# A change to a kernel

A Trainium2 kernel in Tile for eight cores. Each change is traced through the code before it is run; then its result is given, and at the end why.

## The inputs

From the reference program:

~~~python
D_MODEL = 1024
BATCH = 1
SEQ = 4096
DEPTH = 1
N_MEM = 256
D_MIX = D_MODEL
D_GLA = D_MIX // 2
GLA_HEADS = 4
GLA_DK = (D_GLA // 2) // GLA_HEADS
GLA_DV = D_GLA // GLA_HEADS
GLA_RANK = 16
GLA_NORMALIZER = 16.0
CHUNK = 64
D_POOL = D_MIX // 4
POOL_WINDOWS = (2, 4, 8, 16)
POOL_GROUP = D_POOL // len(POOL_WINDOWS)
D_MEM = D_MIX - D_GLA - D_POOL
MEM_HEADS = 4
MEM_DH = D_MEM // MEM_HEADS
EPS = 1e-6
SPLIT_SIZES = (
    GLA_HEADS * GLA_DK,
    GLA_HEADS * GLA_DK,
    D_GLA,
    GLA_RANK,
    D_GLA,
    D_POOL,
    D_POOL,
    D_MEM,
    D_MEM,
)
D_IN = int(sum(SPLIT_SIZES))
SPLIT_IDX = [int(i) for i in np.cumsum(SPLIT_SIZES)[:-1]]
kernel_name = "hybrid_gla_pool_memxattn_block"
_drawn_inputs = setup_float32
def setup_float32(seed: int = 0) -> dict:
    key = jax.random.key(0)
    ks = jax.random.split(key, 14)
    f = jnp.float32
    return {
        "x": jax.random.normal(ks[0], (BATCH, SEQ, D_MODEL), f),
        "mem": jax.random.normal(ks[1], (BATCH, N_MEM, D_MODEL), f),
        "norm_g": 1.0 + 0.02 * jax.random.normal(ks[2], (D_MODEL,), f),
        "w_in": jax.random.normal(ks[3], (D_MODEL, D_IN), f) * D_MODEL ** -0.5,
        "w_gk_up": jax.random.normal(ks[4], (GLA_RANK, GLA_HEADS * GLA_DK), f) * GLA_RANK ** -0.5,
        "b_gk": 0.01 * jax.random.normal(ks[5], (GLA_HEADS * GLA_DK,), f),
        "gla_norm_g": 1.0 + 0.02 * jax.random.normal(ks[6], (GLA_DV,), f),
        "pool_w": jax.random.normal(ks[7], (len(POOL_WINDOWS), POOL_GROUP, POOL_GROUP), f) * POOL_GROUP ** -0.5,
        "pool_scale": 1.0 + 0.02 * jax.random.normal(ks[8], (D_POOL,), f),
        "mem_norm_g": 1.0 + 0.02 * jax.random.normal(ks[9], (D_MODEL,), f),
        "w_mem_kv": jax.random.normal(ks[10], (D_MODEL, 2 * D_MEM), f) * D_MODEL ** -0.5,
        "w_out": jax.random.normal(ks[11], (D_MIX, D_MODEL), f) * D_MIX ** -0.5,
        "final_g": 1.0 + 0.02 * jax.random.normal(ks[12], (D_MODEL,), f),
    }
def setup_float32(seed=0):
    import zlib
    import numpy as np
    out = dict(_drawn_inputs(seed))
    spreads = {}
    factors = {'norm_g': 3.26,
     'b_gk': 52.401,
     'gla_norm_g': 194.51,
     'pool_scale': 110.64,
     'mem_norm_g': 63.144,
     'final_g': 24.219}
    for name, (base, spread) in spreads.items():
        noise = np.random.default_rng([zlib.crc32(name.encode()), seed]).standard_normal(out[name].shape)
        drawn = base * np.exp(spread * noise) if base else spread * noise
        out[name] = __import__('jax').numpy.asarray(drawn.astype(out[name].dtype))
    for name, factor in factors.items():
        out[name] = (out[name] * factor).astype(out[name].dtype)
    return out
def setup_inputs():
    return {k: jnp.asarray(v).astype(jnp.bfloat16) for k, v in setup_float32(0).items()}
~~~

## The kernel

This version passes the check below.

~~~python
import contextlib
import numpy as np
import ml_dtypes
import concourse.bass as bass
import concourse.libnrt as libnrt
from concourse import mybir
from concourse.libnrt import PhysicalAddress, get_dma_mask_from_physical
BF = mybir.dt.bfloat16
F32 = mybir.dt.float32
AF = mybir.ActivationFunctionType
OP = mybir.AluOpType
AX = mybir.AxisListType
ET = mybir.EngineType
NT = 4
KO = 8
EPS = 1e-6
WINDOWS = (2, 4, 8, 16)
GROUPS = [list(range(8))]
WARM = (10, 2, 2)
def input_shard_spec():
    rows = (None, ("core_a", "core_b", "hbm"), None)
    return {"x": rows, "mem": rows}
def _phys(arm, rank):
    return libnrt.logical_to_physical_core_id(
        arm.logical - arm.logical % 8 + rank, arm.node_id_4, trn_type="TRN2"
    )
def _mask(arm, src, dst):
    return get_dma_mask_from_physical(_phys(arm, src), _phys(arm, dst))
def _popc(m):
    return bin(m).count("1")
def _send(cc, arm, dst, src, sem, me, to):
    pa = PhysicalAddress.from_phys(_phys(arm, to), node_id=arm.node_id_4)
    cc.remote_dma(
        dst, src, remote_sem=sem, pid=pa.pnc, routing_id=pa.rid,
        dma_engine_mask=_mask(arm, me, to),
    )
def kernel(tc, ins, outs):
    with tc.manual_schedule(engines={ET.SP}):
        _body(tc, ins, outs)
def _body(tc, ins, outs):
    nc = tc.nc
    V, S, G, T = nc.vector, nc.scalar, nc.gpsimd, nc.tensor
    x = ins["x"].rearrange("b t d -> (b t) d")
    mem = ins["mem"].rearrange("b m d -> (b m) d")
    out = outs[0].rearrange("b t d -> (b t) d")
    w_in = ins["w_in"].rearrange("(ko p) n -> p ko n", p=128)
    w_kv = ins["w_mem_kv"].rearrange("(ko p) n -> p ko n", p=128)
    w_out = ins["w_out"].rearrange("(ko p) n -> p ko n", p=128)
    c_np = np.concatenate([np.eye(128), np.triu(np.ones((128, 128))), np.tile(np.eye(32), (4, 1))], axis=1)
    c_dram = nc.inline_tensor(c_np.astype(ml_dtypes.bfloat16), name="consts_bf")
    cnt = np.zeros((8, 128, 32), np.float32)
    for r in range(8):
        for pr in range(2):
            for half in range(2):
                w = WINDOWS[2 * pr + half]
                for t in range(16):
                    n = min(t + 1, w) if r == 0 else w
                    cnt[r, half * 64:(half + 1) * 64, pr * 16 + t] = 1.0 / n
    cnt_dram = nc.inline_tensor(cnt.reshape(8 * 128, 32), name="counts_f")
    winv = np.zeros((128, 2), np.float32)
    for pr in range(2):
        for half in range(2):
            winv[half * 64:(half + 1) * 64, pr] = 1.0 / WINDOWS[2 * pr + half]
    winv_dram = nc.inline_tensor(winv, name="winv_f")
    with contextlib.ExitStack() as st:
        cst = st.enter_context(tc.sbuf_pool(name="cst", bufs=1))
        wk = st.enter_context(tc.sbuf_pool(name="wk", bufs=2))
        early = contextlib.ExitStack()
        er = early.enter_context(tc.sbuf_pool(name="er", bufs=1))
        ps = st.enter_context(tc.psum_pool(name="ps", bufs=6))
        ptr = st.enter_context(tc.psum_pool(name="ptr", bufs=2))
        def mm():
            return ps.tile([128, 512], F32, name="mm", tag="mm")
        def tr():
            return ptr.tile([128, 1024], BF, name="tr", tag="tr")
        D = nc.sync.dma_start
        rowsA = er.tile([8, 128], BF, name="rowsA")
        S.dma_start(out=rowsA[:], in_=ins["norm_g"].rearrange("(k p) -> k p", p=128))
        S.preload_act_table_set("natural_log_exp_and_others")
        consts = cst.tile([128, 288], BF, name="consts")
        xs = [cst.tile([128, 1024], BF, name=f"x{t}") for t in range(NT)]
        wvl = er.tile([128, KO, 544], BF, name="wvl")
        D(out=xs[0][:], in_=x[0:128, :])
        D(out=consts[:], in_=c_dram[:, :])
        D(out=xs[1][:], in_=x[128:256, :])
        D(out=xs[2][:], in_=x[256:384, :])
        D(out=xs[3][:], in_=x[384:512, :])
        D(out=wvl[:, 0:4], in_=w_in[:, 0:4, 512:1056])
        D(out=wvl[:, 4:8], in_=w_in[:, 4:8, 512:1056])
        wz = er.tile([128, 512], BF, name="wz", tag="w1")
        V.memset(wz[:].bitcast(F32), 0.0)
        rowsB = er.tile([14, 128], BF, name="rowsB")
        V.memset(rowsB[:], 0.0)
        wup = er.tile([128, 256], BF, name="wup")
        V.memset(wup[:].bitcast(F32), 0.0)
        wpool = cst.tile([128, 2, 128], BF, name="wpool")
        V.memset(wpool[:].rearrange("p a b -> p (a b)").bitcast(F32), 0.0)
        for j in range(4):
            D(out=wup[32 * j:32 * j + 16, :], in_=ins["w_gk_up"][:, :])
        for o_, nm, n in ((0, "mem_norm_g", 8), (8, "b_gk", 2), (10, "pool_scale", 2), (12, "gla_norm_g", 1)):
            D(out=rowsB[o_:o_ + n, :], in_=ins[nm].rearrange("(k p) -> k p", p=128))
        mt = er.tile([32, 1024], BF, name="mt")
        D(out=mt[:], in_=mem[:, :])
        wqk = er.tile([128, KO, 512], BF, name="wqk")
        D(out=wqk[:], in_=w_in[:, :, 0:512])
        wkv = er.tile([128, KO, 512], BF, name="wkv")
        D(out=wkv[:], in_=w_kv[:, :, :])
        wu = er.tile([128, KO, 256], BF, name="wu")
        D(out=wu[:], in_=w_in[:, :, 1552:1808])
        wqm = cst.tile([128, KO, 512], BF, name="wqm")
        D(out=wqm[:], in_=w_in[:, :, 2064:2576])
        wg = cst.tile([128, KO, 512], BF, name="wg")
        D(out=wg[:], in_=w_in[:, :, 1040:1552])
        wgp = cst.tile([128, KO, 256], BF, name="wgp")
        D(out=wgp[:], in_=w_in[:, :, 1808:2064])
        for g in range(4):
            h = g % 2
            D(out=wpool[64 * h:64 * h + 64, g // 2, 64 * h:64 * h + 64], in_=ins["pool_w"][g])
        winv_t = cst.tile([128, 2], F32, name="winv")
        D(out=winv_t[:], in_=winv_dram[:, :])
        cnt_t = cst.tile([128, 2, 16], F32, name="cnt")
        pid = nc.sync.partition_id()
        D(out=cnt_t[:].rearrange("p a b -> p (a b)"), in_=cnt_dram[bass.ds(pid * 128, 128), :])
        wo = cst.tile([128, KO, 1024], BF, name="wo")
        D(out=wo[:, 4:8], in_=w_out[:, 4:8])
        D(out=wo[:, 0:4], in_=w_out[:, 0:4])
        fg = cst.tile([128, 1024], BF, name="fg")
        D(out=fg[:], in_=ins["final_g"][:].partition_broadcast(128))
        ident = consts[:, 0:128]
        stack = consts[:, 256:288]
        def zero(eng, ap):
            eng.memset(ap.bitcast(F32), 0.0)
        mhalf = cst.tile([128, 4], F32, name="mhalf")
        G.memset(mhalf[:], -0.5)
        ones = er.tile([128, 4, 128], BF, name="ones")
        G.memset(ones[:], 1.0)
        G.memset(ones[:, :, 0:1], 0.0)
        lland = cst.tile([128, 7, 260], BF, name="lland")
        zero(G, lland[:].rearrange("p a b -> p (a b)"))
        hland = cst.tile([128, 2, 16], BF, name="hland")
        zero(G, hland[:].rearrange("p a b -> p (a b)"))
        qpad = cst.tile([128, 2, 2, 512], BF, name="qpad")
        zero(G, qpad[:].rearrange("p a b c -> p (a b c)"))
        kpad = er.tile([128, 8, 384], BF, name="kpad")
        zero(V, kpad[:].rearrange("p a b -> p (a b)"))
        sT = [cst.tile([128, 4, 128], BF, name=f"sT{c}") for c in range(NT)]
        for c in range(NT):
            zero(V, sT[c][:].rearrange("p a b -> p (a b)"))
        kmpad = cst.tile([128, 2, 2, 256], BF, name="kmpad")
        vmpad = cst.tile([128, 4, 384], BF, name="vmpad")
        def warm(n):
            p = mm()
            for _ in range(n):
                T.matmul(p[:], wz[:, 0:128], wz[:], start=True, stop=True)
        warm(WARM[0])
        colsA_ps = tr()
        T.transpose(colsA_ps[:, 0:8], rowsA[:], ident[0:8, 0:8])
        cols = cst.tile([128, 8], F32, name="cols")
        V.tensor_copy(cols[:], colsA_ps[:, 0:8])
        def rstd_of(ss, n, tag):
            p = ss.shape[0]
            r = wk.tile([128, n], F32, name="rsr" + tag, tag="rsr" + tag, bufs=4)
            G.tensor_scalar(r[0:p], ss, EPS, None, OP.add)
            G.tensor_tensor(r[0:p], r[0:p], mhalf[0:p, 0:n], OP.pow)
            return r
        def norm(src, n):
            junk = wk.tile([128, 1024], BF, name="junk", tag="junk", bufs=1)
            ss = wk.tile([128, 1], F32, name="ssx", tag="ssx", bufs=4)
            S.activation(junk[0:n, :], src[:], AF.Square, scale=1.0 / 32.0, accum_out=ss[0:n])
            return rstd_of(ss[0:n], 1, "x")
        def normalised(src, r, n):
            xn = er.tile([128, 1024], BF, name="xn", tag="xn", bufs=2)
            V.tensor_scalar(xn[0:n, :], src[:], r[0:n], None, OP.mult)
            return xn
        def transposed(xn, n):
            p = tr()
            for k in range(KO):
                T.transpose(p[:, n * k:n * k + n], xn[0:n, 128 * k:128 * k + 128], ident[0:n, 0:n])
            return p
        def times_g(dst, p, n, g):
            V.tensor_tensor(dst, p[:, 0:KO * n].rearrange("p (k t) -> p k t", k=KO),
                            g.unsqueeze(2).to_broadcast([128, KO, n]), OP.mult)
        def feat(w, c0, n=512, t0=0):
            p = mm()
            for k in range(KO):
                T.matmul(p[:, 0:n], w[:, k, c0:c0 + 128], xT[:, k, t0:t0 + n], start=k == 0, stop=k == KO - 1)
            return p
        xT = cst.tile([128, KO, 512], BF, name="xT")
        v = [cst.tile([128, 512], BF, name=f"v{t}") for t in range(NT)]
        def v_proj(t):
            p = mm()
            for k in range(KO):
                T.matmul(p[:], xT[:, k, 128 * t:128 * t + 128], wvl[:, k, 0:512], start=k == 0, stop=k == KO - 1)
            S.copy(v[t][:], p[:])
        def x_out(t, p):
            times_g(xT[:, :, 128 * t:128 * t + 128], p, 128, cols[:])
        with tc.manual_schedule(engines={ET.Pool, ET.PE, ET.Activation}):
            r = [norm(xs[0], 128), norm(xs[1], 128)]
            xn = [normalised(xs[0], r[0], 128), normalised(xs[1], r[1], 128)]
            p0 = transposed(xn[0], 128)
            x_out(0, p0)
            warm(WARM[1])
            p1 = transposed(xn[1], 128)
            r += [norm(xs[2], 128), norm(xs[3], 128)]
            xn.append(normalised(xs[2], r[2], 128))
            x_out(1, p1)
            warm(WARM[2])
            p2 = transposed(xn[2], 128)
            v_proj(0)
            xn.append(normalised(xs[3], r[3], 128))
            x_out(2, p2)
            p3 = transposed(xn[3], 128)
            v_proj(1)
            x_out(3, p3)
        zero(G, kmpad[:].rearrange("p a b c -> p (a b c)"))
        zero(G, vmpad[:].rearrange("p a b -> p (a b)"))
        lr_ps = mm()
        for i in range(2):
            for j in range(4):
                T.matmul(lr_ps[32 * j:32 * j + 32, :], wvl[:, 4 * i + j, 512:544], xT[:, 4 * i + j, :],
                         start=i == 0, stop=i == 1, tile_position=(0, 32 * j))
        lr = er.tile([128, 512], BF, name="lr", tag="w1")
        V.tensor_copy(lr[:], lr_ps[:])
        colsB_ps = tr()
        T.transpose(colsB_ps[:, 0:14], rowsB[:], ident[0:14, 0:14])
        colsB = cst.tile([128, 13], F32, name="colsB")
        V.tensor_copy(colsB[:], colsB_ps[:, 0:13])
        half = cst.tile([128, 3], F32, name="half")
        V.tensor_scalar(half[:], colsB[:, 10:13], 0.5, None, OP.mult)
        v_proj(2)
        Eq, Ek, Em, El, zs = [], [], [], [], []
        Bt = cst.tile([128, 2], F32, name="Bt")
        sp, mn, cum = [], [], []
        for g in range(2):
            z = mm()
            T.matmul(z[:], wup[:, 128 * g:128 * g + 128], lr[:], start=True, stop=True)
            bg = colsB[:, 8 + g:9 + g]
            a = er.tile([128, 512], F32, name=f"gka{g}", tag=f"gka{g}")
            S.activation(a[:], z[:], AF.Abs, bias=bg)
            S.activation(a[:], a[:], AF.Exp, scale=-1.0)
            S.activation(a[:], a[:], AF.Ln, bias=1.0)
            m = er.tile([128, 512], F32, name="gkm", tag="gkm", bufs=2)
            V.tensor_scalar(m[:], z[:], bg, 0.0, OP.add, OP.min)
            sp.append(a)
            mn.append(m)
        tc.keep_in_program_order(S.preload_act_table_set("exp_and_others"))
        v_proj(3)
        rm = norm(mt, 32)
        mn_ = normalised(mt, rm, 32)
        pm = transposed(mn_, 32)
        mT = er.tile([128, KO, 32], BF, name="mT")
        for g in range(2):
            m = mn[g]
            V.tensor_tensor(m[:], m[:], sp[g][:], OP.subtract)
            cum = er.tile([128, 4, 128], F32, name="cum", tag="cum")
            V.tensor_tensor_scan(cum[:].rearrange("p c t -> p (c t)"), ones[:].rearrange("p c t -> p (c t)"),
                                 m[:], 0.0, OP.mult, OP.add)
            cc_ = m[:].rearrange("p (c t) -> p c t", c=NT)
            V.tensor_tensor(cc_, cum[:], cum[:, :, 63:64].to_broadcast([128, 4, 128]), OP.subtract)
            eq = cst.tile([128, 4, 128], F32, name=f"eq{g}")
            ek = er.tile([128, 4, 128], F32, name=f"ek{g}", tag=f"gka{g}")
            S.activation(ek[:], cc_, AF.Exp, scale=-1.0 / 16.0)
            S.activation(eq[:], cc_, AF.Exp, scale=1.0 / 16.0)
            em = cst.tile([128, 4], F32, name=f"em{g}")
            S.activation(em[:], cum[:, :, 63], AF.Exp, scale=1.0 / 16.0)
            V.reduce_sum(Bt[:, g:g + 1], cum[:, :, 127], axis=AX.X)
            Eq.append(eq); Ek.append(ek); Em.append(em)
            if g == 0:
                times_g(mT[:], pm, 32, colsB[:, 0:8])
        k_ps = [feat(wqk, 256)]
        kv_ps = mm()
        for i in range(2):
            for j in range(4):
                T.matmul(kv_ps[32 * j:32 * j + 32, :], mT[:, 4 * i + j, :], wkv[:, 4 * i + j, :],
                         start=i == 0, stop=i == 1, tile_position=(0, 32 * j))
        kvs = er.tile([128, 512], BF, name="kvs", tag="w1")
        S.copy(kvs[:], kv_ps[:])
        k_ps.append(feat(wqk, 384))
        kvT_ps = mm()
        for j in range(4):
            T.matmul(kvT_ps[:, 32 * j:32 * j + 32], kvs[:, 128 * j:128 * j + 128], stack, start=True, stop=True)
        kvT = cst.tile([128, 128], BF, name="kvT")
        S.copy(kvT[:], kvT_ps[:, 0:128])
        kvall = cst.tile([128, 8, 128], BF, name="kvall")
        with tc.collective(replica_groups=GROUPS, shared_outs=[kvall[:]], sems=1, stream="mem") as cc:
            cc.remote_dma_broadcast_einops(kvall[:], kvT[:], remote_sem=cc.sems[0], repeat="R p f -> S p R f")
            cc.wait_inc(cc.sems[0], 16, acquire=[kvall[:]])
        kd = [er.tile([128, 512], BF, name=f"kd{g}") for g in range(2)]
        for g in range(2):
            V.tensor_tensor(kd[g][:], k_ps[g][:], Ek[g][:].rearrange("p c t -> p (c t)"), OP.mult)
        for g in range(2):
            el = cst.tile([128, 4], F32, name=f"el{g}")
            V.tensor_tensor(el[:], Em[g][:], Eq[g][:, :, 127], OP.mult)
            El.append(el)
        uT = [cst.tile([128, 16 + 512], F32, name=f"uT{g}") for g in range(2)]
        hsend = cst.tile([128, 2, 16], BF, name="hsend")
        def u_proj(g):
            p = feat(wu, 128 * g)
            S.copy(uT[g][:, 16:528], p[:])
            V.tensor_copy(hsend[:, g, :], p[:, 496:512])
        u_proj(0)
        p = tr()
        for c in range(NT):
            for g in range(2):
                T.transpose(p[:, 128 * (2 * c + g):128 * (2 * c + g) + 128], kd[g][:, 128 * c:128 * c + 128], ident)
        for i in range(2):
            S.copy(kpad[:, 4 * i:4 * i + 4].rearrange("p a (h d) -> p a h d", h=2)[:, :, :, 0:64],
                   p[:, 512 * i:512 * i + 512].rearrange("p (a h d) -> p a h d", a=4, h=2))
        u_proj(1)
        A = [[None] * NT for _ in range(2)]
        for c in range(NT):
            s = mm()
            for g in range(2):
                for h in range(2):
                    T.matmul(s[:, 128 * g:128 * g + 128], kpad[:, 2 * c + g, 128 * h:128 * h + 128],
                             v[c][:, 128 * (2 * g + h):128 * (2 * g + h) + 128], start=h == 0, stop=h == 1)
                A[g][c] = cst.tile([128, 128], F32, name=f"A{g}{c}")
                S.activation(A[g][c][:], s[:, 128 * g:128 * g + 128], AF.Copy, scale=Eq[g][:, c, 127:128])
        lsend = cst.tile([128, 260], BF, name="lsend")
        V.tensor_copy(lsend[:, 256:258], Bt[:])
        V.tensor_tensor(lsend[:, 258:260], Bt[:], lsend[:, 256:258], OP.subtract)
        cur = [A[0][0], A[1][0]]
        for c in range(1, NT):
            for g in range(2):
                if c < NT - 1:
                    nxt = wk.tile([128, 128], F32, name="Ls", tag=f"Ls{g}")
                    dst = nxt[:]
                else:
                    dst = lsend[:, 128 * g:128 * g + 128]
                V.scalar_tensor_tensor(dst, cur[g][:], El[g][:, c:c + 1], A[g][c][:], OP.mult, OP.add)
                cur[g] = nxt
        with tc.collective(replica_groups=GROUPS, shared_outs=[lland[:], hland[:]], sems=2, stream="state") as cc:
            for arm in tc.SwitchCoreId([ET.Pool], n=128):
                rk = arm.logical % 8
                if rk == 7:
                    cc.wait_entry_barrier(synchronizes=[lland[:], hland[:]])
                if rk < 7:
                    _send(cc, arm, hland[:].rearrange("p a b -> p (a b)"), hsend[:].rearrange("p a b -> p (a b)"),
                          cc.sems[1], rk, rk + 1)
                for q in range(rk + 1, 8):
                    _send(cc, arm, lland[:, rk, :], lsend[:], cc.sems[0], rk, q)
                if rk > 0:
                    cc.wait_inc(cc.sems[0], sum(_popc(_mask(arm, q, rk)) for q in range(rk)), acquire=[lland[:]], expected_ns=3000)
                    cc.wait_inc(cc.sems[1], _popc(_mask(arm, rk - 1, rk)), acquire=[hland[:]], expected_ns=3000)
        tri = er.tile([128, 4, 128], mybir.dt.uint16, name="tri")
        for h in range(4):
            V.tensor_copy(tri[:, h, :], consts[:, 128:256])
        for g in range(2):
            p = feat(wqk, 128 * g)
            for h in range(2):
                hs = slice(64 * h, 64 * h + 64)
                V.scalar_tensor_tensor(qpad[hs, g, h, :], p[hs, :], 0.125,
                                       Eq[g][hs].rearrange("p c t -> p (c t)"), OP.mult, OP.mult)
        def scores(c):
            p = mm()
            for g in range(2):
                T.matmul(p[:, 256 * g:256 * g + 256], kd[g][:, 128 * c:128 * c + 128],
                         qpad[:, g, :, 128 * c:128 * c + 128], start=True, stop=True)
            V.copy_predicated(sT[c][:], tri[:], p[:].rearrange("p (h t) -> p h t", h=4))
        gate = [cst.tile([128, 8, 256], BF, name=f"gate{h}") for h in range(2)]
        mixT = [cst.tile([128, KO, 256], BF, name=f"mixT{h}") for h in range(2)]
        pooled = [cst.tile([128, 512], BF, name=f"pooled{pr}") for pr in range(2)]
        def gate_chunk(hf, i, w, c0):
            p = feat(w, c0, 256, 256 * hf)
            th = wk.tile([128, 256], F32, name="th", tag="th")
            S.activation(th[:], p[:, 0:256], AF.Tanh, scale=0.5)
            V.scalar_tensor_tensor(gate[hf][:, i, :], th[:], 1.0, p[:, 0:256], OP.add, OP.mult)
        GATES = [(wg, 0), (wg, 128), (wg, 256), (wg, 384), (wgp, 0), (wgp, 128), (wqm, 256), (wqm, 384)]
        def gates(hf, *idx):
            for i in idx:
                gate_chunk(hf, i, *GATES[i])
        qm = {}
        def q_mem(hf):
            for g in range(2):
                p = feat(wqm, 128 * g, 256, 256 * hf)
                qm[hf, g] = wk.tile([128, 256], BF, name="qm", tag=f"qm{g}")
                S.copy(qm[hf, g][:], p[:, 0:256])
        Pt = {}
        def att_scores(t):
            hf, lo = t // 2, 128 * (t % 2)
            sp = []
            mx = wk.tile([128, 4], F32, name="mx", tag="mx")
            for g in range(2):
                p = mm()
                T.matmul(p[:], qm[hf, g][:, lo:lo + 128], kmpad[:, g].rearrange("p h m -> p (h m)"), start=True, stop=True)
                V.reduce_max(mx[:, 2 * g:2 * g + 2], p[:].rearrange("p (h m) -> p h m", h=2), axis=AX.X)
                sp.append(p)
            nmx = wk.tile([128, 4], F32, name="nmx", tag="nmx")
            V.tensor_scalar(nmx[:], mx[:], -0.125, None, OP.mult)
            P = wk.tile([128, 4, 256], BF, name="P", tag="P")
            sm = wk.tile([128, 4], F32, name="sm", tag="sm")
            for h in range(4):
                S.activation(P[:, h, :], sp[h // 2][:, 256 * (h % 2):256 * (h % 2) + 256], AF.Exp,
                             bias=nmx[:, h:h + 1], scale=0.125, accum_out=sm[:, h:h + 1])
            rs = wk.tile([128, 4], F32, name="rs", tag="rs")
            V.reciprocal(rs[:], sm[:])
            for h in range(4):
                V.tensor_scalar(P[:, h, :], P[:, h, :], rs[:, h:h + 1], 0.5, OP.mult, OP.mult)
            Pt[t] = P
        PTt = {}
        def att_T(t):
            P = Pt[t]
            p = tr()
            for h in range(4):
                for mc in range(2):
                    T.transpose(p[:, 128 * (2 * h + mc):128 * (2 * h + mc) + 128], P[:, h, 128 * mc:128 * mc + 128], ident)
            PT = wk.tile([128, 8, 128], BF, name="PT", tag="PT")
            S.copy(PT[:].rearrange("p a t -> p (a t)"), p[:])
            PTt[t] = PT
        def att_out(t):
            hf, ls = t // 2, slice(128 * (t % 2), 128 * (t % 2) + 128)
            o = mm()
            for g in range(2):
                for i in range(4):
                    h, mc = i // 2, i % 2
                    T.matmul(o[:, 128 * g:128 * g + 128], vmpad[:, 2 * mc + g, 128 * h:128 * h + 128],
                             PTt[t][:, 2 * (2 * g + h) + mc, :], start=i == 0, stop=i == 3)
            V.tensor_tensor(mixT[hf][:, 6:8, ls], o[:, 0:256].rearrange("p (g t) -> p g t", g=2),
                            gate[hf][:, 6:8, ls], OP.mult)
        def mem_kv():
            for g in range(2):
                for h in range(2):
                    hs = slice(64 * h, 64 * h + 64)
                    V.tensor_copy(kmpad[hs, g, h, :].rearrange("p (r m) -> p r m", r=8), kvall[hs, :, 32 * g:32 * g + 32])
            vT_ = er.tile([128, 1024], BF, name="vT", tag="xn", bufs=2)
            vT = vT_[:, 0:512].rearrange("p (g m) -> p g m", g=2)
            V.tensor_copy(vT.rearrange("p g (r m) -> p g r m", r=8),
                          kvall[:, :, 64:128].rearrange("p r (g m) -> p g r m", g=2))
            p = tr()
            for mc in range(2):
                for g in range(2):
                    T.transpose(p[:, 128 * (2 * mc + g):128 * (2 * mc + g) + 128], vT[:, g, 128 * mc:128 * mc + 128], ident)
            S.copy(vmpad[:].rearrange("p a (h d) -> p a h d", h=2)[:, :, :, 0:64],
                   p[:, 0:512].rearrange("p (a h d) -> p a h d", a=4, h=2))
        def windows(pr):
            u = uT[pr]
            G.tensor_copy(u[:, 0:16], hland[:, pr, :])
            s2 = wk.tile([128, 1024], F32, name="s2", tag="yf")
            s4 = wk.tile([128, 1024], F32, name="s4", tag="yf")
            G.tensor_tensor(s2[:, 1:528], u[:, 1:528], u[:, 0:527], OP.add)
            if pr == 0:
                G.tensor_copy(s4[0:64, 16:528], s2[0:64, 16:528])
                G.tensor_tensor(s4[64:128, 16:528], s2[64:128, 16:528], s2[64:128, 14:526], OP.add)
            else:
                G.tensor_tensor(s4[:, 3:528], s2[:, 3:528], s2[:, 1:526], OP.add)
                G.tensor_tensor(s2[:, 7:528], s4[:, 7:528], s4[:, 3:524], OP.add)
                G.tensor_copy(s4[0:64, 16:528], s2[0:64, 16:528])
                G.tensor_tensor(s4[64:128, 16:528], s2[64:128, 16:528], s2[64:128, 8:520], OP.add)
            V.scalar_tensor_tensor(pooled[pr][:], s4[:, 16:528], winv_t[:, pr:pr + 1], u[:, 16:528], OP.mult, OP.subtract)
            tmp = wk.tile([128, 16], F32, name="ptmp", tag="ptmp")
            V.tensor_tensor(tmp[:], s4[:, 16:32], cnt_t[:, pr, :], OP.mult)
            V.tensor_tensor(pooled[pr][:, 0:16], tmp[:], u[:, 16:32], OP.subtract)
        def pool_out(hf):
            for pr in range(2):
                p = mm()
                T.matmul(p[:, 0:256], wpool[:, pr, :], pooled[pr][:, 256 * hf:256 * hf + 256], start=True, stop=True)
                V.scalar_tensor_tensor(mixT[hf][:, 4 + pr, :], p[:, 0:256], half[:, pr:pr + 1], gate[hf][:, 4 + pr, :],
                                       OP.mult, OP.mult)
        obs = {}
        def gla_o(t):
            ts_ = slice(128 * t, 128 * t + 128)
            o = mm()
            for h in range(4):
                g = h // 2
                hs = slice(128 * h, 128 * h + 128)
                T.matmul(o[:, hs], sT[t][:, h, :], v[t][:, hs], start=True, stop=False)
                T.matmul(o[:, hs], qpad[:, g, h % 2, ts_], Sp[g][t][:], start=False, stop=True)
            so = wk.tile([128, 4], F32, name="so", tag="so")
            junk = wk.tile([128, 1024], BF, name="junk", tag="junk", bufs=1)
            for h in range(4):
                S.activation(junk[:, 0:128], o[:, 128 * h:128 * h + 128], AF.Square, scale=128 ** -0.5, accum_out=so[:, h:h + 1])
            r = rstd_of(so[:], 4, "o")
            ob = wk.tile([128, 4, 128], BF, name="ob", tag="ob")
            V.tensor_tensor(ob[:], o[:].rearrange("p (h d) -> p h d", h=4), r[:].unsqueeze(2).to_broadcast([128, 4, 128]), OP.mult)
            obs[t] = ob
        def gla_T(t):
            hf, ls = t // 2, slice(128 * (t % 2), 128 * (t % 2) + 128)
            p = tr()
            for h in range(4):
                T.transpose(p[:, 128 * h:128 * h + 128], obs[t][:, h, :], ident)
            V.scalar_tensor_tensor(mixT[hf][:, 0:4, ls], p[:, 0:512].rearrange("p (h t) -> p h t", h=4), half[:, 2:3],
                                   gate[hf][:, 0:4, ls], OP.mult, OP.mult)
        out_v = out.rearrange("(r t p) d -> t r p d", t=NT, p=128)
        def finish(cc, t):
            hf, ls = t // 2, slice(128 * (t % 2), 128 * (t % 2) + 128)
            yf = wk.tile([128, 1024], F32, name="yf", tag="yf")
            junk = wk.tile([128, 1024], BF, name="junk", tag="junk", bufs=1)
            sy = wk.tile([128, 2], F32, name="sy", tag="sy")
            y = wk.tile([128, 1024], BF, name="y", tag="y", bufs=3)
            last = t == NT - 1
            yg = wk.tile([128, 1024], F32, name="yg", tag="yf") if last else None
            for n in range(2):
                ns = slice(512 * n, 512 * n + 512)
                p = mm()
                for i, k in enumerate((4, 5, 6, 7, 0, 1, 2, 3)):
                    T.matmul(p[:], mixT[hf][:, k, ls], wo[:, k, ns], start=i == 0, stop=i == KO - 1)
                V.tensor_tensor(yf[:, ns], p[:], xs[t][:, ns], OP.add)
                S.activation(junk[:, ns], yf[:, ns], AF.Square, scale=1.0 / 32.0, accum_out=sy[:, n:n + 1])
                if last:
                    V.tensor_tensor(yg[:, ns], yf[:, ns], fg[:, ns], OP.mult)
            a = wk.tile([128, 1], F32, name="rsay", tag="rsay")
            G.tensor_tensor(a[:], sy[:, 0:1], sy[:, 1:2], OP.add)
            r = rstd_of(a[:], 1, "z")
            if last:
                S.activation(y[:, 0:384], yg[:, 0:384], AF.Copy, scale=r[:])
                V.tensor_scalar(y[:, 384:1024], yg[:, 384:1024], r[:], None, OP.mult)
            else:
                V.scalar_tensor_tensor(y[:], yf[:], r[:], fg[:], OP.mult, OP.mult)
            for arm in tc.SwitchCoreId([ET.Pool, ET.SP], n=128):
                rk = arm.logical % 8
                if rk != 0:
                    _send(cc, arm, land[t][:, rk - 1, :], y[:], cc.sems[t], rk, 0)
                else:
                    if t == 0:
                        cc.wait_entry_barrier(synchronizes=[l[:] for l in land])
                    nc.sync.dma_start(out=out_v[t, 0], in_=y[:])
                    cc.wait_inc(cc.sems[t], sum(_popc(_mask(arm, q, 0)) for q in range(1, 8)), acquire=[land[t][:]])
                    for q in range(1, 8):
                        nc.sync.dma_start(out=out_v[t, q], in_=land[t][:, q - 1, :])
        Dr = cst.tile([128, 7, 2], F32, name="Dr")
        Sp = [[None] * NT for _ in range(2)]
        cur = [None, None]
        def horner(lo, hi):
            if lo == 0:
                V.tensor_tensor(Dr[:], lland[:, :, 256:258], lland[:, :, 258:260], OP.add)
                S.activation(Dr[:], Dr[:], AF.Exp, scale=1.0 / 16.0)
            for r in range(lo, hi):
                for g in range(2):
                    L = lland[:, r, 128 * g:128 * g + 128]
                    nxt = wk.tile([128, 128], F32, name="Sin", tag=f"Sin{g}")
                    if r == 0:
                        V.tensor_copy(nxt[:], L)
                    else:
                        V.scalar_tensor_tensor(nxt[:], cur[g][:], Dr[:, r, g:g + 1], L, OP.mult, OP.add)
                    cur[g] = nxt
        def chunk_states():
            for c in range(NT):
                for g in range(2):
                    Sp[g][c] = cst.tile([128, 128], BF, name=f"Sp{g}{c}")
                    S.activation(Sp[g][c][:], cur[g][:], AF.Copy, scale=Em[g][:, c:c + 1])
                    if c < NT - 1:
                        nxt = wk.tile([128, 128], F32, name="Sin", tag=f"Sin{g}")
                        V.scalar_tensor_tensor(nxt[:], cur[g][:], El[g][:, c:c + 1], A[g][c][:], OP.mult, OP.add)
                        cur[g] = nxt
        q_mem(0)
        gates(0, 6)
        scores(0)
        scores(1)
        mem_kv()
        gates(0, 7)
        att_scores(0)
        scores(2)
        scores(3)
        early.close()
        lp = st.enter_context(tc.sbuf_pool(name="lp", bufs=1, reuse_waits="tile"))
        land = [lp.tile([128, 7, 1024], BF, name=f"land{t}") for t in range(NT)]
        gates(0, 0)
        att_scores(1)
        horner(0, 7)
        gates(0, 1)
        att_T(0)
        chunk_states()
        gates(0, 2)
        windows(0)
        windows(1)
        att_out(0)
        att_T(1)
        gates(0, 3)
        att_out(1)
        gla_o(0)
        gates(0, 4)
        gla_o(1)
        gates(0, 5)
        pool_out(0)
        gla_T(0)
        q_mem(1)
        with tc.collective(replica_groups=GROUPS, shared_outs=[l[:] for l in land], sems=4, stream="out") as cc:
            finish(cc, 0)
            gla_T(1)
            att_scores(2)
            gates(1, 6)
            finish(cc, 1)
            gates(1, 7)
            att_scores(3)
            gates(1, 0)
            att_T(2)
            gates(1, 1)
            att_out(2)
            att_T(3)
            gates(1, 2)
            gla_o(2)
            att_out(3)
            gates(1, 3)
            gla_o(3)
            gates(1, 4, 5)
            pool_out(1)
            gla_T(2)
            finish(cc, 2)
            gla_T(3)
            finish(cc, 3)
~~~

## The check

Each version is built for the chip and then run in the instruction-level simulator with its race detector on. The run must end, and the outputs must be finite and agree with the reference within bounds. A version can fail by a data race, a semaphore race, a deadlock, NaN or inf, wrong values, a read of memory that it has not written, or a refusal by the build. The simulator fills memory that was never written with NaN and refuses most reads of bytes that still belong to an earlier tile. Tile gives a tile its slot at its first write; tiles of one tag take their slots in the order in which the code first writes them, while other ready work may be reordered; a deadlock over slots is found when the kernel is built.

## Change 1, to the kernel above

~~~diff
--- before.py
+++ after.py
@@ -48,20 +48,25 @@
     w_out = ins["w_out"].rearrange("(ko p) n -> p ko n", p=128)
     c_np = np.concatenate([np.eye(128), np.triu(np.ones((128, 128))), np.tile(np.eye(32), (4, 1))], axis=1)
     c_dram = nc.inline_tensor(c_np.astype(ml_dtypes.bfloat16), name="consts_bf")
-    cnt = np.zeros((8, 128, 32), np.float32)
-    for r in range(8):
-        for pr in range(2):
-            for half in range(2):
-                w = WINDOWS[2 * pr + half]
-                for t in range(16):
-                    n = min(t + 1, w) if r == 0 else w
-                    cnt[r, half * 64:(half + 1) * 64, pr * 16 + t] = 1.0 / n
-    cnt_dram = nc.inline_tensor(cnt.reshape(8 * 128, 32), name="counts_f")
-    winv = np.zeros((128, 2), np.float32)
-    for pr in range(2):
-        for half in range(2):
-            winv[half * 64:(half + 1) * 64, pr] = 1.0 / WINDOWS[2 * pr + half]
-    winv_dram = nc.inline_tensor(winv, name="winv_f")
+    def band(first):
+        b = np.zeros((128, 4, 128), np.float64)
+        for gi, w in enumerate(WINDOWS):
+            for t in range(128):
+                n = min(t + 1, w) if first else w
+                b[max(0, t - w + 1):t + 1, gi, t] = 1.0 / n
+                b[t, gi, t] -= 1.0
+        return b.reshape(128, 512)
+    corner = np.zeros((32, 4, 128), np.float64)
+    for gi, w in enumerate(WINDOWS):
+        for t in range(w - 1):
+            corner[32 + t - w + 1:, gi, t] = 1.0 / w
+    bfl = ml_dtypes.bfloat16
+    hi = band(True).astype(bfl)
+    lo = (band(True) - hi.astype(np.float64)).astype(bfl)[0:32]
+    b_dram = nc.inline_tensor(band(False).astype(bfl), name="band")
+    bc_dram = nc.inline_tensor(corner.reshape(32, 512).astype(bfl), name="corner")
+    b0_dram = nc.inline_tensor(np.concatenate([hi] + [band(False).astype(bfl)] * 7), name="band_first")
+    bl_dram = nc.inline_tensor(np.concatenate([lo] + [np.zeros_like(lo)] * 7), name="band_first_lo")
     with contextlib.ExitStack() as st:
         cst = st.enter_context(tc.sbuf_pool(name="cst", bufs=1))
         wk = st.enter_context(tc.sbuf_pool(name="wk", bufs=2))
@@ -116,11 +121,15 @@
         for g in range(4):
             h = g % 2
             D(out=wpool[64 * h:64 * h + 64, g // 2, 64 * h:64 * h + 64], in_=ins["pool_w"][g])
-        winv_t = cst.tile([128, 2], F32, name="winv")
-        D(out=winv_t[:], in_=winv_dram[:, :])
-        cnt_t = cst.tile([128, 2, 16], F32, name="cnt")
+        bm = cst.tile([128, 4, 128], BF, name="bm")
+        D(out=bm[:].rearrange("p a b -> p (a b)"), in_=b_dram[:, :])
+        bc = cst.tile([128, 4, 128], BF, name="bc")
+        D(out=bc[96:128].rearrange("p a b -> p (a b)"), in_=bc_dram[:, :])
+        b0 = cst.tile([128, 4, 128], BF, name="b0")
+        bl = cst.tile([32, 4, 128], BF, name="bl")
         pid = nc.sync.partition_id()
-        D(out=cnt_t[:].rearrange("p a b -> p (a b)"), in_=cnt_dram[bass.ds(pid * 128, 128), :])
+        D(out=b0[:].rearrange("p a b -> p (a b)"), in_=b0_dram[bass.ds(pid * 128, 128), :])
+        D(out=bl[:].rearrange("p a b -> p (a b)"), in_=bl_dram[bass.ds(pid * 32, 32), :])
         wo = cst.tile([128, KO, 1024], BF, name="wo")
         D(out=wo[:, 4:8], in_=w_out[:, 4:8])
         D(out=wo[:, 0:4], in_=w_out[:, 0:4])
@@ -137,8 +146,8 @@
         G.memset(ones[:, :, 0:1], 0.0)
         lland = cst.tile([128, 7, 260], BF, name="lland")
         zero(G, lland[:].rearrange("p a b -> p (a b)"))
-        hland = cst.tile([128, 2, 16], BF, name="hland")
-        zero(G, hland[:].rearrange("p a b -> p (a b)"))
+        hland = cst.tile([128, 256], BF, name="hland")
+        zero(G, hland[:])
         qpad = cst.tile([128, 2, 2, 512], BF, name="qpad")
         zero(G, qpad[:].rearrange("p a b c -> p (a b c)"))
         kpad = er.tile([128, 8, 384], BF, name="kpad")
@@ -147,7 +156,7 @@
         for c in range(NT):
             zero(V, sT[c][:].rearrange("p a b -> p (a b)"))
         kmpad = cst.tile([128, 2, 2, 256], BF, name="kmpad")
-        vmpad = cst.tile([128, 4, 384], BF, name="vmpad")
+        vm = cst.tile([128, 2, 256], BF, name="vm")
         def warm(n):
             p = mm()
             for _ in range(n):
@@ -213,7 +222,6 @@
             v_proj(1)
             x_out(3, p3)
         zero(G, kmpad[:].rearrange("p a b c -> p (a b c)"))
-        zero(G, vmpad[:].rearrange("p a b -> p (a b)"))
         lr_ps = mm()
         for i in range(2):
             for j in range(4):
@@ -292,13 +300,14 @@
             el = cst.tile([128, 4], F32, name=f"el{g}")
             V.tensor_tensor(el[:], Em[g][:], Eq[g][:, :, 127], OP.mult)
             El.append(el)
-        uT = [cst.tile([128, 16 + 512], F32, name=f"uT{g}") for g in range(2)]
-        hsend = cst.tile([128, 2, 16], BF, name="hsend")
-        def u_proj(g):
-            p = feat(wu, 128 * g)
-            S.copy(uT[g][:, 16:528], p[:])
-            V.tensor_copy(hsend[:, g, :], p[:, 496:512])
-        u_proj(0)
+        us = [cst.tile([128, 256], BF, name=f"us{t}") for t in range(NT)]
+        def u_proj(*tiles):
+            for t in tiles:
+                p = mm()
+                for k in range(KO):
+                    T.matmul(p[:, 0:256], xT[:, k, 128 * t:128 * t + 128], wu[:, k, :], start=k == 0, stop=k == KO - 1)
+                S.copy(us[t][:], p[:, 0:256])
+        u_proj(3, 0)
         p = tr()
         for c in range(NT):
             for g in range(2):
@@ -306,7 +315,7 @@
         for i in range(2):
             S.copy(kpad[:, 4 * i:4 * i + 4].rearrange("p a (h d) -> p a h d", h=2)[:, :, :, 0:64],
                    p[:, 512 * i:512 * i + 512].rearrange("p (a h d) -> p a h d", a=4, h=2))
-        u_proj(1)
+        u_proj(1, 2)
         A = [[None] * NT for _ in range(2)]
         for c in range(NT):
             s = mm()
@@ -335,13 +344,12 @@
                 if rk == 7:
                     cc.wait_entry_barrier(synchronizes=[lland[:], hland[:]])
                 if rk < 7:
-                    _send(cc, arm, hland[:].rearrange("p a b -> p (a b)"), hsend[:].rearrange("p a b -> p (a b)"),
-                          cc.sems[1], rk, rk + 1)
+                    _send(cc, arm, hland[96:128, :], us[NT - 1][96:128, :], cc.sems[1], rk, rk + 1)
                 for q in range(rk + 1, 8):
                     _send(cc, arm, lland[:, rk, :], lsend[:], cc.sems[0], rk, q)
                 if rk > 0:
-                    cc.wait_inc(cc.sems[0], sum(_popc(_mask(arm, q, rk)) for q in range(rk)), acquire=[lland[:]], expected_ns=3000)
-                    cc.wait_inc(cc.sems[1], _popc(_mask(arm, rk - 1, rk)), acquire=[hland[:]], expected_ns=3000)
+                    cc.wait_inc(cc.sems[0], sum(_popc(_mask(arm, q, rk)) for q in range(rk)), acquire=[lland[:]], expected_ns=6000)
+                    cc.wait_inc(cc.sems[1], _popc(_mask(arm, rk - 1, rk)), acquire=[hland[:]], expected_ns=6000)
         tri = er.tile([128, 4, 128], mybir.dt.uint16, name="tri")
         for h in range(4):
             V.tensor_copy(tri[:, h, :], consts[:, 128:256])
@@ -394,12 +402,10 @@
                              bias=nmx[:, h:h + 1], scale=0.125, accum_out=sm[:, h:h + 1])
             rs = wk.tile([128, 4], F32, name="rs", tag="rs")
             V.reciprocal(rs[:], sm[:])
-            for h in range(4):
-                V.tensor_scalar(P[:, h, :], P[:, h, :], rs[:, h:h + 1], 0.5, OP.mult, OP.mult)
-            Pt[t] = P
+            Pt[t] = P, rs
         PTt = {}
         def att_T(t):
-            P = Pt[t]
+            P = Pt[t][0]
             p = tr()
             for h in range(4):
                 for mc in range(2):
@@ -407,21 +413,29 @@
             PT = wk.tile([128, 8, 128], BF, name="PT", tag="PT")
             S.copy(PT[:].rearrange("p a t -> p (a t)"), p[:])
             PTt[t] = PT
+        ons = {}
         def att_out(t):
+            o = mm()
+            for h in range(4):
+                for mc in range(2):
+                    T.matmul(o[:, 64 * h:64 * h + 64], PTt[t][:, 2 * h + mc, :], vm[:, mc, 64 * h:64 * h + 64],
+                             start=mc == 0, stop=mc == 1)
+            on = wk.tile([128, 4, 64], BF, name="on", tag="on")
+            V.tensor_tensor(on[:], o[:, 0:256].rearrange("p (h d) -> p h d", h=4),
+                            Pt[t][1][:].unsqueeze(2).to_broadcast([128, 4, 64]), OP.mult)
+            ons[t] = on
+        def att_oT(t):
             hf, ls = t // 2, slice(128 * (t % 2), 128 * (t % 2) + 128)
-            o = mm()
-            for g in range(2):
-                for i in range(4):
-                    h, mc = i // 2, i % 2
-                    T.matmul(o[:, 128 * g:128 * g + 128], vmpad[:, 2 * mc + g, 128 * h:128 * h + 128],
-                             PTt[t][:, 2 * (2 * g + h) + mc, :], start=i == 0, stop=i == 3)
-            V.tensor_tensor(mixT[hf][:, 6:8, ls], o[:, 0:256].rearrange("p (g t) -> p g t", g=2),
-                            gate[hf][:, 6:8, ls], OP.mult)
+            p = tr()
+            for g in range(2):
+                T.transpose(p[:, 128 * g:128 * g + 128], ons[t][:, 2 * g:2 * g + 2, :].rearrange("p h d -> p (h d)"), ident)
+            V.scalar_tensor_tensor(mixT[hf][:, 6:8, ls], p[:, 0:256].rearrange("p (g t) -> p g t", g=2), 0.5,
+                                   gate[hf][:, 6:8, ls], OP.mult, OP.mult)
         def mem_kv():
             for g in range(2):
                 for h in range(2):
                     hs = slice(64 * h, 64 * h + 64)
-                    V.tensor_copy(kmpad[hs, g, h, :].rearrange("p (r m) -> p r m", r=8), kvall[hs, :, 32 * g:32 * g + 32])
+                    S.copy(kmpad[hs, g, h, :].rearrange("p (r m) -> p r m", r=8), kvall[hs, :, 32 * g:32 * g + 32])
             vT_ = er.tile([128, 1024], BF, name="vT", tag="xn", bufs=2)
             vT = vT_[:, 0:512].rearrange("p (g m) -> p g m", g=2)
             V.tensor_copy(vT.rearrange("p g (r m) -> p g r m", r=8),
@@ -430,26 +444,26 @@
             for mc in range(2):
                 for g in range(2):
                     T.transpose(p[:, 128 * (2 * mc + g):128 * (2 * mc + g) + 128], vT[:, g, 128 * mc:128 * mc + 128], ident)
-            S.copy(vmpad[:].rearrange("p a (h d) -> p a h d", h=2)[:, :, :, 0:64],
-                   p[:, 0:512].rearrange("p (a h d) -> p a h d", a=4, h=2))
+            S.copy(vm[:].rearrange("p a f -> p (a f)"), p[:, 0:512])
         def windows(pr):
-            u = uT[pr]
-            G.tensor_copy(u[:, 0:16], hland[:, pr, :])
-            s2 = wk.tile([128, 1024], F32, name="s2", tag="yf")
-            s4 = wk.tile([128, 1024], F32, name="s4", tag="yf")
-            G.tensor_tensor(s2[:, 1:528], u[:, 1:528], u[:, 0:527], OP.add)
-            if pr == 0:
-                G.tensor_copy(s4[0:64, 16:528], s2[0:64, 16:528])
-                G.tensor_tensor(s4[64:128, 16:528], s2[64:128, 16:528], s2[64:128, 14:526], OP.add)
-            else:
-                G.tensor_tensor(s4[:, 3:528], s2[:, 3:528], s2[:, 1:526], OP.add)
-                G.tensor_tensor(s2[:, 7:528], s4[:, 7:528], s4[:, 3:524], OP.add)
-                G.tensor_copy(s4[0:64, 16:528], s2[0:64, 16:528])
-                G.tensor_tensor(s4[64:128, 16:528], s2[64:128, 16:528], s2[64:128, 8:520], OP.add)
-            V.scalar_tensor_tensor(pooled[pr][:], s4[:, 16:528], winv_t[:, pr:pr + 1], u[:, 16:528], OP.mult, OP.subtract)
-            tmp = wk.tile([128, 16], F32, name="ptmp", tag="ptmp")
-            V.tensor_tensor(tmp[:], s4[:, 16:32], cnt_t[:, pr, :], OP.mult)
-            V.tensor_tensor(pooled[pr][:, 0:16], tmp[:], u[:, 16:32], OP.subtract)
+            p = mm()
+            for t in range(NT):
+                b, prev = (b0, hland) if t == 0 else (bm, us[t - 1])
+                ts_ = slice(128 * t, 128 * t + 128)
+                for h in range(2):
+                    gi, o = 2 * pr + h, p[64 * h:64 * h + 64, ts_]
+                    f = slice(64 * gi, 64 * gi + 64)
+                    T.matmul(o, us[t][:, f], b[:, gi, :], start=True, stop=False, tile_position=(0, 64 * h))
+                for h in range(2):
+                    gi, o = 2 * pr + h, p[64 * h:64 * h + 64, ts_]
+                    f = slice(64 * gi, 64 * gi + 64)
+                    T.matmul(o, prev[96:128, f], bc[96:128, gi, :], start=False, stop=t > 0, tile_position=(96, 64 * h))
+                if t == 0:
+                    for h in range(2):
+                        gi, o = 2 * pr + h, p[64 * h:64 * h + 64, ts_]
+                        T.matmul(o, us[0][0:32, 64 * gi:64 * gi + 64], bl[:, gi, :], start=False, stop=True,
+                                 tile_position=(0, 64 * h))
+            S.copy(pooled[pr][:], p[:])
         def pool_out(hf):
             for pr in range(2):
                 p = mm()
@@ -561,18 +575,20 @@
         att_T(0)
         chunk_states()
         gates(0, 2)
-        windows(0)
-        windows(1)
         att_out(0)
         att_T(1)
         gates(0, 3)
         att_out(1)
+        att_oT(0)
         gla_o(0)
         gates(0, 4)
         gla_o(1)
+        att_oT(1)
+        windows(0)
+        windows(1)
         gates(0, 5)
+        gla_T(0)
         pool_out(0)
-        gla_T(0)
         q_mem(1)
         with tc.collective(replica_groups=GROUPS, shared_outs=[l[:] for l in land], sems=4, stream="out") as cc:
             finish(cc, 0)
@@ -581,20 +597,22 @@
             gates(1, 6)
             finish(cc, 1)
             gates(1, 7)
+            att_T(2)
+            gates(1, 0)
             att_scores(3)
-            gates(1, 0)
-            att_T(2)
             gates(1, 1)
             att_out(2)
+            gla_o(2)
+            gates(1, 2)
             att_T(3)
-            gates(1, 2)
-            gla_o(2)
+            att_oT(2)
+            gates(1, 3)
             att_out(3)
-            gates(1, 3)
+            gates(1, 4, 5)
+            gla_T(2)
+            pool_out(1)
             gla_o(3)
-            gates(1, 4, 5)
-            pool_out(1)
-            gla_T(2)
+            att_oT(3)
             finish(cc, 2)
             gla_T(3)
             finish(cc, 3)
~~~

### Trace

1. Hunks in diff order.
   - Host constants: `cnt`/`winv` go; `band`, `corner`, `band_first`, `band_first_lo` come.
   - Loads: `bm`, `bc` (rows 96:128), `b0`, `bl` (32 rows).
   - `hland` becomes [128,256]; `vmpad` becomes `vm` without its zeroing.
   - `uT`/`hsend` become token-major `us[0..3]`; `u_proj(3, 0)` and `u_proj(1, 2)`.
   - State send: `us[3][96:128]` to `hland[96:128]`; `expected_ns` 6000.
   - Attention: normalisation moves after the product; new tag `on`; new `att_oT`; `kmpad` copies go to ScalarE.
   - `windows` becomes banded matmuls into one `mm` bank, then `S.copy`.
   - The call order changes.

2. Constants. `hi` is [128,512], so `b0_dram` is [1024,512], and `bass.ds(pid * 128, 128)` at pid 7 reads rows 896..1023. `bl_dram` is [256,512], and pid 7 reads 224..255. Corner at w=16: t=0 sets rows 17..31, and t=14 sets row 31. Row 32+s stands for token s<0, so t=0 covers tokens -15..-1, as required. Bands 1/w and 1/w-1 are exact in bf16 for w = 2, 4, 8, 16. In the first band the inexact 1/n occurs at t<16, rows 0..15, so 32 rows of `lo` cover it. The values are right.

3. Space. Removed from `cst`: uT 4224, vmpad 3072, cnt 128, winv 32, hsend 64 and hland 64, or 7584 bytes. Added: four band tiles 4096, us 2048, hland 512 and vm 1024, or 7680. In `wk`, `on` adds 1024 and `ptmp` drops 128. Growth is 992 bytes. The sum is about 113952 for `cst`, 36800 for `wk` and 58368 for `er` (`lp` is 57344), or 209120. The Trainium skill's SBUF page leaves about 208 KiB, 212992 bytes. It fits with about 3.8 KiB over.

4. Are all read bytes written? `bc` is written and read only at 96:128. `bl` is full on its 32 rows. `vm` is filled by `S.copy(vm[:].rearrange("p a f -> p (a f)"), p[:, 0:512])`, from four transposes covering 512 columns. `hland` is zeroed entirely, so rank 0 multiplies zeros by the corner. `us[t]` is written in full by `S.copy`. Nothing is unwritten.

5. The halo exchange. Rank rk sends 32 partitions of 256 values to rk+1; the wait counts `_popc(_mask(arm, rk - 1, rk))`, the same mask as the send. Rank 0 does not wait, and rank 7 does not send a halo. Source `us[3]` is never rewritten. Every core that sends does so before it waits, so no ring forms. How the builder splits 32 partitions over the mask is not printed.

6. Attention output. Block 2·mc+g of the transpose becomes `vm[:, mc, 128g:128g+128]`, and head h=2g+hh sits at 64h. For h=0, mc=0 starts and mc=1 accumulates before h=1 starts. The later `start` clears bits of finished columns only, and the data stays. `rs` multiplies per token and head; 0.5 returns in `att_oT`. One PSUM operand per vector instruction is kept. Values agree with the old product.

7. Slots. `rs` has two slots: rs(2) needs `att_out(0)`, and rs(3) needs `att_out(1)`, both earlier. `on`(2) needs `att_oT(0)`, and `on`(3) needs `att_oT(1)`, both before the collective. PT(2) and PT(3) need `att_out(0)` and `att_out(1)`. ob(2) needs `gla_T(0)`, and ob(3) needs `gla_T(1)`; both precede. `windows` may hold one `mm` bank of six while `hland` arrives, which depends on no `mm` tile after it. No cycle.

8. Are gates and mixT rows ready in the new order? `att_oT(0)` follows gates 6 and 7; `gla_T(0)` follows gates 0..3; `pool_out(0)` follows gates 4 and 5. In half 1, `gla_T(2)` comes after `gates(1, 3)`, `pool_out(1)` after `gates(1, 4, 5)`, and `att_oT(3)` precedes `finish(cc, 2)`. All mixT rows exist before each finish.

9. Accumulation bits in `windows`. At t=0, `start=True` for h=0 clears the bank on quadrants 0 and 1, and for h=1 on quadrants 2 and 3; columns 0:128 become set. The corner and `bl` matmuls add. At t=1 the clear leaves the finished columns' data alone. At t=3, columns 384:512 behave alike. The bit rules hold.

10. Which part of the array do these matmuls use? At t=0, in issue order:
    - K=128 at (0,0), then (0,64).
    - `prev[96:128, f]`, K=32, at `tile_position=(96, 64 * h)`: (96,0), (96,64).
    - `us[0][0:32, ...]`, K=32, at `tile_position=(0, 64 * h)`: (0,0), (0,64).

    The third pair uses rows 0..31, the second rows 96..127. Both write bank `p`, columns 0:128; (96,0) and (0,0) share quadrants 0 and 1, the very same words. Both are 32-row, 64-column tiles, so one tiling mode, 128 fp32 columns each.

11. Does anything separate (96,0) from (0,0)? Between them stands only (96,64), on other columns of the array. The Trainium skill's TensorE page has matmuls on distinct row groups run concurrently, starting about 4 ns apart. Its PSUM page says different row tiles cannot access one bank at the same time, that software must synchronise them, and that such writes into one bank × quadrant raise a collision at four or more columns. Both are TensorE instructions on one tile, so only queue order stands between them; queue order is enough except across row tiles. No line puts a wait or another PSUM tile there.

12. Do t=1..3 repeat it? Within each of t=1..3 stand only K=128 and K=32 at 96, whose rows overlap; the `bl` matmuls run only under `if t == 0`. The exposure is at least t=0 for pr=0 and pr=1, on every core.

13. Weighing. Layout, values, slots, space and semaphores close. What stays open is the pair of row tiles, 96 and 0, accumulating into the same words of one bank with nothing but issue order between them. It sits in straight-line code on every core. Were the simulator to treat PE writes as ordered, the result would be right and the version would pass; whether it models row-tile concurrency is not shown. The forecast is a PSUM bank conflict in `windows`, with real doubt.

Verdict before the run: it fails with a data race (chance of passing: 45 in 100).

### Result

The version failed with a data race.

~~~text
concourse.bass_interp.WorkerRaceCondition: Worker process crashed during simulation: 1 (exit code 1), 2 (exit code 1), 3 (exit code 1), 4 (exit code 1), 5 (exit code 1), 6 (exit code 1), 7 (exit code 1), 8 (exit code 1)
Worker 1 raised bass_rust.PsumBankConflict: PSUM bank conflict (core 0): PE WRITE(mm_1735) and the earlier PE WRITE(mm_1735) both use PSUM bank 5, partitions 0-31, and nothing orders them: the earlier instruction is PE instruction #682 and engine PE is only synchronized with PE instructions through #624. PSUM collision: two Tensor Engine matmuls from different row tiles (stationary operands at SBUF partitions 96 and 0, tiling mode 32x64) write the same PSUM bank quadrant (partitions 0-63 and 0-63) without ordering. The PE array runs different row tiles of one tiling mode concurrently; on trn2  [cut]
Prior Instruction I-1738 :  PE Matmult wait:S[DMAHW4_88]>=64 out=[dt.float32@mm_1735_set:[[512, 64], [1, 128]]] in=[dt.bfloat16@bc_163_set+49152:[[512, 32], [1, 128]], dt.bfloat16@hland_183_set+24576:[[256, 32], [1, 64]]] start_tensor_calc=False stop_tensor_calc=False tile_size=(32, 64) tile_position=(96, 0) ldweights=False  layer=timed_kernel
Current Instruction I-1740 :  PE Matmult wait:S[DMAHW6_88]>=64 out=[dt.float32@mm_1735_set:[[512, 64], [1, 128]]] in=[dt.bfloat16@bl_166_set:[[512, 32], [1, 128]], dt.bfloat16@us0_467_set:[[256, 32], [1, 64]]] start_tensor_calc=False stop_tensor_calc=True tile_size=(32, 64) tile_position=(0, 0) ldweights=False  layer=timed_kernel
Prior Instruction Traceback:
File "kernel.py", line 39, in kernel
_body(tc, ins, outs)
File "kernel.py", line 587, in _body
windows(0)
File "kernel.py", line 460, in windows
T.matmul(o, prev[96:128, f], bc[96:128, gi, :], start=False, stop=t > 0, tile_position=(96, 64 * h))
~~~

## Trying a fix

Steps 10 and 11 found this fault. I-1738 is the corner matmul at (96, 0), I-1740 the `bl` matmul at (0, 0); both write `mm_1735`, bank 5, partitions 0-63, in mode 32x64, and PE is synchronized only through #624.

~~~diff
--- before.py
+++ after.py
@@ -63,5 +63,5 @@
     bfl = ml_dtypes.bfloat16
     hi = band(True).astype(bfl)
-    lo = (band(True) - hi.astype(np.float64)).astype(bfl)[0:32]
+    lo = (band(True) - hi.astype(np.float64)).astype(bfl)
     b_dram = nc.inline_tensor(band(False).astype(bfl), name="band")
     bc_dram = nc.inline_tensor(corner.reshape(32, 512).astype(bfl), name="corner")
@@ -127,8 +127,8 @@
         D(out=bc[96:128].rearrange("p a b -> p (a b)"), in_=bc_dram[:, :])
         b0 = cst.tile([128, 4, 128], BF, name="b0")
-        bl = cst.tile([32, 4, 128], BF, name="bl")
+        bl = cst.tile([128, 4, 128], BF, name="bl")
         pid = nc.sync.partition_id()
         D(out=b0[:].rearrange("p a b -> p (a b)"), in_=b0_dram[bass.ds(pid * 128, 128), :])
-        D(out=bl[:].rearrange("p a b -> p (a b)"), in_=bl_dram[bass.ds(pid * 32, 32), :])
+        D(out=bl[:].rearrange("p a b -> p (a b)"), in_=bl_dram[bass.ds(pid * 128, 128), :])
         wo = cst.tile([128, KO, 1024], BF, name="wo")
         D(out=wo[:, 4:8], in_=w_out[:, 4:8])
@@ -462,5 +462,5 @@
                     for h in range(2):
                         gi, o = 2 * pr + h, p[64 * h:64 * h + 64, ts_]
-                        T.matmul(o, us[0][0:32, 64 * gi:64 * gi + 64], bl[:, gi, :], start=False, stop=True,
+                        T.matmul(o, us[0][:, 64 * gi:64 * gi + 64], bl[:, gi, :], start=False, stop=True,
                                  tile_position=(0, 64 * h))
             S.copy(pooled[pr][:], p[:])
~~~

The `bl` product now spans all 128 rows, so 96 is the only 32-row tile left in `windows`. Rows 16 to 127 of `lo` are zero, so the sums stay. `bl` already reserved 1024 bytes on every partition, so no space is added. A K=128 matmul now follows the corner within t=0, as it already did at t=1. A fault hidden behind the first, perhaps in the halo exchange or in slots, is the remaining risk. Chance of passing: 84 in 100.

The patched version passed the check.

The run confirms that `bl` over all 128 rows removes the conflict in both calls of `windows`; it does not show how a chip behaves, where the patched version was not run. One phrase above the run needs correcting: at t=1 the K=128 pair stands before the corner pair, and before the patch the K=128 pairs that directly follow a corner pair are those of t=2 and t=3. The patch cures the fault: (96, 0) and (96, 64) share the one 32-row position left, and the `bl` matmul, with K=128, covers all rows of the array, those at 96 included, so it is no separate row tile of that mode. It gives up the 32-row form of the correction: `bl_dram` grows from 256 to 1024 rows, mostly zeros. The code shows no further place to mend.

## Why change 1 failed

The deciding rule is in the Trainium skill's PSUM page and in the message: different row tiles of one tiling mode may not write one bank quadrant at the same time, and software must order them. Before the change, `windows` ran on GpSimd and VectorE over SBUF tiles and issued no matmul, so no such pair existed.

A chip is exposed too: the skill page measured error 1004 for such writes at four or more fp32 columns, and these write 128. This kernel on a chip: not run.

The trace in hindsight. The forecast before the first run was right. Steps 10 and 11 decided it.

Step 5 left the split of 32 partitions over the mask open; the message reports no semaphore fault, but the run stopped early, and the patched version, which keeps that send, passed. Step 13 doubted that the simulator models row-tile concurrency; the message settles that it checks for it.

To carry over. When two matmuls, of one accumulation group or not, run on different row tiles of one tiling mode with nothing but issue order between them, check whether they write the same PSUM bank quadrant; issue order on the Tensor Engine does not order row tiles.
